# A change to a kernel

A Trainium2 kernel in raw Bass for eight cores. Each change is traced through the code before it is run; then its result is given, and at the end why.

## The inputs

From the reference program:

~~~python
D_MODEL = 1024
BATCH = 32
SEQ = 2048
DEPTH = 1
MIX_WIDTH = D_MODEL
POOL_WIDTH = MIX_WIDTH // 2
POOL_WINDOWS = (2, 4, 8, 16)
POOL_GROUPS = len(POOL_WINDOWS)
POOL_CH = POOL_WIDTH // POOL_GROUPS
SGU_WIDTH = MIX_WIDTH - POOL_WIDTH
SGU_HEADS = 4
SGU_HD = SGU_WIDTH // SGU_HEADS
CHUNK = 128
IN_COLS = POOL_WIDTH + 2 * SGU_WIDTH
D_FF = int(math.ceil((8 * D_MODEL / 3) / 256) * 256)
LN_EPS = 1e-5
DEEPNORM_ALPHA = float((2.0 * DEPTH) ** 0.25)
DEEPNORM_BETA = float((8.0 * DEPTH) ** -0.25)
kernel_name = "hybrid_pool_sgu_deepnorm_layer"
def setup_inputs(seed: int = 0) -> dict:
    key = jax.random.key(seed)
    ks = jax.random.split(key, 16)
    f32 = jnp.float32
    def nrm(k, shape, scale):
        return jax.random.normal(k, shape, f32) * scale
    return {
        "x": jax.random.normal(ks[0], (BATCH, SEQ, D_MODEL), f32),
        "w_in": nrm(ks[1], (DEPTH, D_MODEL, IN_COLS), D_MODEL ** -0.5),
        "pool_w": nrm(ks[2], (DEPTH, POOL_GROUPS, POOL_CH, POOL_CH), POOL_CH ** -0.5),
        "pool_scale": 1.0 + nrm(ks[3], (DEPTH, POOL_WIDTH), 0.1),
        "sgu_ln_g": 1.0 + nrm(ks[4], (DEPTH, SGU_WIDTH), 0.01),
        "sgu_ln_b": nrm(ks[5], (DEPTH, SGU_WIDTH), 0.01),
        "sgu_w": nrm(ks[6], (DEPTH, SGU_HEADS, CHUNK, CHUNK), CHUNK ** -0.5),
        "sgu_b": 1.0 + nrm(ks[7], (DEPTH, SGU_HEADS, CHUNK), 0.01),
        "w_out": nrm(ks[8], (DEPTH, MIX_WIDTH, D_MODEL), MIX_WIDTH ** -0.5 * DEEPNORM_BETA),
        "ln1_g": 1.0 + nrm(ks[9], (DEPTH, D_MODEL), 0.01),
        "ln1_b": nrm(ks[10], (DEPTH, D_MODEL), 0.01),
        "w_gate_up": nrm(ks[11], (DEPTH, D_MODEL, 2 * D_FF), D_MODEL ** -0.5),
        "w_down": nrm(ks[12], (DEPTH, D_FF, D_MODEL), D_FF ** -0.5 * DEEPNORM_BETA),
        "ln2_g": 1.0 + nrm(ks[13], (DEPTH, D_MODEL), 0.01),
        "ln2_b": nrm(ks[14], (DEPTH, D_MODEL), 0.01),
    }
~~~

## The kernel

This version passes the check below. Parts that the changes do not touch are left out, as marked.

~~~python
import numpy as np
from contextlib import ExitStack
import concourse.bass as bass
import concourse.mybir as mybir
from concourse.bass_utils import run_bass_kernel_spmd
F32 = mybir.dt.float32
F16 = mybir.dt.float16
AF = mybir.ActivationFunctionType
ALU = mybir.AluOpType
N_CORES = 8
D = 1024
SEQ = 2048
TOK = 4 * SEQ
T = 1024
NT = TOK // T
DFF = 2816
NJ = DFF // 128
NH = NJ // 2
ALPHA = float(2.0 ** 0.25)
# ... lines 20 to 25 left out
    def wait_ge(self, sem, value):
        if self.seen.get(sem.name, 0) < value:
            self.seen[sem.name] = value
            self.engine.wait_ge(sem, value)
SEMAPHORES = (
# ... lines 31 to 38 stand in the diff
GATE_HEAD = ((1, 0), (2, 0), (1, 1), (1, 2), (2, 1), (6, 0), (6, 1), (5, 0), (7, 0), (3, 0), (4, 0), (2, 2),
             (5, 1), (7, 1), (6, 2), (3, 1), (4, 1))
GATE_STEP = ((1, 0), (5, 1), (2, 0), (7, 1), (6, 0), (3, 1), (4, 1))
GATE_UP = GATE_HEAD + tuple((p, c - d) for c in range(3, NJ + 1) for p, d in GATE_STEP if c - d < NJ)
GATE_UP_AT = {x: i + 1 for i, x in enumerate(GATE_UP)}
N_GU = len(GATE_UP)
# ... lines 45 to 48 left out
XB = (5, 6, 7, 4)
YB = (0, 1, 2, 3)
PLAIN_BANKS = (5, 6, 7, 4, 0, 1, 2, 3)
KPARTS = ((0, 4), (4, 8), (8, 11))
# ... lines 53 to 56 left out
GATE0 = (0, 4, 1, 5, 2, 6, 3, 7)
GATE0_BANK = (0, 1, 2, 3, 0, 1, 2, 3)
FOLD_BANK = (5, 6, 7, 4, 5, 6, 7, 4)
# ... lines 60 to 74 stand in the diff
    return 2 * t + i // 4 + 1 if t + 1 < NT else 2 * t + i + 1
def n_sq1(t, b):
    return 16 * t + b + 1 - (8 if t == NT - 1 else 0)
# ... lines 78 to 85 left out
def chunk_table():
# ... lines 87 to 89 left out
        at[key] = (slot, had[slot])
    for t in range(NT):
        if t == NT - 2:
# ... lines 93 to 99 stand in the diff
        if t + 1 < NT:
            for i in range(4):
                put(("out", t + 1, i), (4 + n + i) % 7)
# ... lines 103 to 107 left out
def build_nc():
    nc = bass.Bass("TRN2", target_bir_lowering=False)
    def din(name, shape):
        return nc.dram_tensor(name, list(shape), F32, kind="ExternalInput").ap()
# ... lines 112 to 130 left out
    w_dn_d = din("w_down", [NH, 128, 4, 512])
# ... lines 132 to 134 left out
    scr_dn = nc.dram_tensor("scr_dn", [7, 128, NH * 512], F16, kind="Internal").ap()
    scr_in = nc.dram_tensor("scr_in", [6, 128, 2048], F16, kind="Internal").ap()
    scr_out = nc.dram_tensor("scr_out", [4, 128, 2048], F16, kind="Internal").ap()
    with ExitStack() as es:
        def sb(name, shape, dt):
            return es.enter_context(nc.sbuf_tensor("sb_" + name, list(shape), dt))
        aR = sb("a", [128, 2 * NJ * 512], F16)
        hT = sb("hT", [128, 7 * 2048], F16)
        H = sb("h", [128, 12, D], F32)
        M = sb("mix", [128, 8, T], F16)
        XS = sb("xs", [128, 8192], F16)
        ring = sb("ring", [128, 7 * 2048], F16)
# ... lines 147 to 151 left out
        wsT = sb("wsT", [128, 4, 128], F16)
# ... lines 153 to 157 left out
        halo = sb("halo", [128, 4, 16], F16)
# ... lines 159 to 161 left out
        stv = sb("stv", [128, 8, 12], F32)
        junk = sb("junk", [128, D], F16)
        ps = es.enter_context(nc.psum_tensor("ps", [128, 8, 512], F32))
# ... lines 165 to 177 stand in the diff
            return region[:, byte_lo // 2: byte_lo // 2 + n]
        def rw(s, lo=0, hi=2048):
            return ring[:, s * 2048 + lo: s * 2048 + hi]
        def rk4(s):
            return rw(s).rearrange("p (k c) -> p k c", k=4)
        def rk8(s):
            return rw(s).rearrange("p (k c) -> p k c", k=8)
        def gblk(j, i, n=1):
            o = (j % 4) * 3584 + i * 512
            return ring[:, o: o + n * 512]
        Xh = [XS[:, half * 4096:(half + 1) * 4096].rearrange("p (k t) -> p k t", k=8) for half in range(2)]
        A_HALF = NJ * 1024
        A11, A12, A21, A22 = 0, NH * 1024, A_HALF, A_HALF + NH * 1024
        E1 = 16384
        XP_O, XP_W, Y_O = 12288, 1280, 8192
        U_O, Z_O = A_HALF + 14336, A_HALF + 6144
# ... lines 194 to 205 left out
        def hTv(n, k0=0, k1=4):
# ... lines 207 to 211 left out
        fold = hv(hT, 20480, 4096)
        sguw32, mask32 = fv(hT, 0, 512), fv(hT, 2048, 512)
        sb16, bs32, pw32, pw16 = hv(hT, 4096, 512), fv(hT, 5120, 512), fv(hT, 7168, 512), hv(hT, 9216, 512)
# ... lines 215 to 220 left out
        def tmp(t):
            r = M2 if t == NT - 1 else XS
            return ([fv(r, q * 2048, 512) for q in range(2)], [fv(r, 4096 + q * 2048, 512) for q in range(2)],
                    [fv(r, 8192 + q * 2048, 512) for q in range(2)], [hv(r, 12288 + q * 1024, 512) for q in range(2)],
                    [hv(r, 14336 + q * 1024, 512) for q in range(2)])
        TMP = [tmp(t) for t in range(NT)]
        def a1v(j):
# ... lines 228 to 238 stand in the diff
            w = Once(e)
            def group(bank, pairs, start=True, stop=True):
                n = len(pairs)
                for i, (lhsT, rhs) in enumerate(pairs):
                    ins = e.matmul(ps[:, bank, :], lhsT=lhsT, rhs=rhs, start=start and i == 0,
# ... lines 244 to 247 left out
            def in_weights(t, i):
# ... lines 249 to 253 left out
                else:
                    s, n = CHUNK[("in", t, i)]
                    w.wait_ge(t_chunk[s], 16 * n)
            def x_half(t, half):
                if t:
                    w.wait_ge(t_x[half], 16 * t)
# ... lines 260 to 265 left out
            def v_stage(t):
                sl = [rk4(in_slot(t, i)) for i in range(2)]
                def pairs(b, k0, k1):
# ... lines 269 to 317 left out
            def setup():
# ... lines 319 to 330 left out
                for i in range(8):
                    dh, g = i // 4, i % 4
                    bank = FOLD_BANK[i]
# ... lines 334 to 341 left out
            def gate(t, k, bank):
                half, h = k // 4, k % 4
# ... lines 344 to 349 left out
            def out_stage(t):
                w.wait_ge(S["dM"], 4 * t + 4)
                for i in range(16):
                    dh, b = out_at(t, i)
# ... lines 354 to 381 left out
            def product(t, name, j):
# ... lines 383 to 406 left out
                elif name == 2:
                    if j:
                        w.wait_ge(S["ds1"], NJ * t + j)
                    elif t + 1 == NT:
                        w.wait_ge(S["ddn"], n_dd(t - 1, 27))
# ... lines 412 to 419 left out
                elif name == 7:
                    if j:
                        w.wait_ge(S["da1"], NJ * t + j)
                    elif t + 1 == NT:
                        w.wait_ge(S["ddn"], n_dd(t - 1, 23))
# ... lines 425 to 428 left out
                bank = 4 if name == 2 else 3 if name in (7, 4) else j % 3
                wv = gblk(j, blk).rearrange("p (k f) -> p k f", k=4)
                h = h_side(side)
                group(bank, [(wv[:, k, :], h[:, k, :]) for k in range(4)], name in (1, 2, 7),
                      True).then_inc(S["pgu"], 1)
            def gate_up(t):
                k = 0
                for n, (name, j) in enumerate(GATE_UP):
                    product(t, name, j)
                    c = j if name in (1, 2, 6) else j + 1
                    if n >= len(GATE_HEAD) and name in (2, 3) and t + 1 < NT and k < 8:
                        bank = 5 + (7 - k) % 3
# ... lines 441 to 444 left out
                        gate(t + 1, k, bank)
                        k += 1
                    if c == NJ and t:
                        down(t, n - (N_GU - 4))
# ... lines 449 to 478 stand in the diff
                k0, k1 = KPARTS[n // 4] if n < 12 else (0, NH)
                base = t - 1
                bank = (XB if phase in (0, 2, 4, 6) else YB)[i]
                for c in range(k0 // 4, (k1 + 3) // 4):
                    s, had = CHUNK[("dn", t, 3 * phase + c)]
                    w.wait_ge(t_chunk[s], 16 * had)
                if phase == 0:
                    src = hv(aR, A11, NH * 512)
                    w.wait_ge(S["dm1"], NJ * t + k1)
                    if k0 == 0 and i < 3:
                        w.wait_ge(S["dg1"], 8 * min(t + 2, NT))
                    elif k0 == 0:
                        w.wait_ge(S["ds1"], NJ * (t + 1))
                elif phase == 1:
                    src = hv(aR, A12, NH * 512)
                    w.wait_ge(S["dm1"], NJ * (t + 1))
                    w.wait_ge(S["al2"], NJ * (t + 1))
                    w.wait_ge(S["da1"], NJ * (t + 1))
                elif phase == 2:
                    src = hv(aR, A11, NH * 512)
                    w.wait_ge(S["das"], 24 * base + 18)
                    w.wait_ge(S["ddn"], n_dd(t, i))
                elif phase == 3:
                    src = hv(aR, A21, NH * 512)
                    if t + 2 == NT:
                        w.wait_ge(S["do"], 16 * (t + 1) + 13 + i)
                    else:
                        w.wait_ge(S["ddn"], n_dd(t, 4 + i))
                elif phase == 4:
                    src = hv(hT, E1, NH * 512)
                    w.wait_ge(S["ddn"], n_dd(t, 8 + i))
                elif phase == 5:
                    src = hv(aR, A22, NH * 512)
                    w.wait_ge(S["dm2"], NJ * (t + 1))
                    w.wait_ge(S["ddn"], n_dd(t, 12 + i))
                else:
                    src = hv(aR, A12, NH * 512)
                    w.wait_ge(S["das"], 24 * base + 24)
                    w.wait_ge(S["ddn"], n_dd(t, 16 + i))
                pairs = []
# ... lines 519 to 522 left out
                if k1 == NH:
                    ins.then_inc(S["pdn"], 1)
# ... lines 525 to 545 left out
        def act_program(e):
            w = Once(e)
            def gelu_v(t, b):
# ... lines 549 to 554 stand in the diff
            def copy_p(t, q):
                g, half = q // 2, q % 2
                w.wait_ge(S["pp"], 8 * t + q + 1)
                e.activation(out=xp[:, g, 16 + half * 512:16 + half * 512 + 512], in_=ps[:, q, :],
                             func=AF.Copy).then_inc(S["ap"], 1)
            def gelu_u(t, q, bank):
                c, half = q // 2, q % 2
                w.wait_ge(S["pu"], 8 * t + q + 1)
                e.activation(out=uv[:, c, half * 512:half * 512 + 512], in_=ps[:, bank, :],
# ... lines 564 to 576 left out
            def normalise(t, b):
                r = row1(t, b)
                w.wait_ge(S["qc1"], 2 * t + b // 4 + 1)
# ... lines 580 to 585 left out
            def copy1(t, j):
                w.wait_ge(S["pgu"], n_gu(t, 1, j))
                if j == 0:
                    w.wait_ge(S["pu"], 8 * min(t + 2, NT))
                e.activation(out=TMP[t][0][j % 2], in_=ps[:, j % 3, :], func=AF.Copy).then_inc(S["as1"], 1)
            def copy2(t, j):
                w.wait_ge(S["pgu"], n_gu(t, 6, j))
                if t or j > 1:
                    w.wait_ge(S["da1"], NJ * t + j - 1)
                e.activation(out=TMP[t][1][j % 2], in_=ps[:, j % 3, :], func=AF.Copy).then_inc(S["as2"], 1)
            def copy4(t, j):
                w.wait_ge(S["pgu"], n_gu(t, 5, j))
                if t or j > 1:
                    w.wait_ge(S["da2"], NJ * t + j - 1)
                e.activation(out=TMP[t][2][j % 2], in_=ps[:, j % 3, :], func=AF.Copy).then_inc(S["as4"], 1)
# ... lines 601 to 686 left out
        def dve_program(e):
            w = Once(e)
            def tt(out, in0, in1, op):
                return e.tensor_tensor(out=out, in0=in0, in1=in1, op=op)
# ... lines 691 to 706 left out
            def v_normal(t, b):
                w.wait_ge(S["qv2"], 4 * t + b // 2 + 1)
                e.tensor_scalar(out=zv[:, b, :], in0=gv[b % 4], scalar1=stv[:, b, 6:7], scalar2=stv[:, b, 9:10],
                                op0=ALU.subtract, op1=ALU.mult).then_inc(S["dzv"], 1)
            def pool_scan(t, g):
                odd, win = t % 2, WINDOWS[g]
                w.wait_ge(S["ap"], 8 * t + 2 * g + 2)
                w.wait_ge(S["qpad"], 4 * t + g + 1)
                w.wait_ge(S["dM"], 4 * t + g)
                if odd:
                    w.wait_ge(S["dyl"], 4 * (t // 2) + g + 1)
                e.tensor_tensor_scan(out=yv, data0=xp[:, g, 16:1040], data1=xp[:, g, 16 - win:1040 - win],
                                     initial=ylast[:, g:g + 1] if odd else 0.0, op0=ALU.add,
                                     op1=ALU.subtract).then_inc(S["dsc"], 1)
                w.wait_ge(S["dsc"], 4 * t + g + 1)
                if not odd:
                    e.tensor_copy(out=ylast[:, g:g + 1], in_=yv[:, T - 1:T]).then_inc(S["dyl"], 1)
                    w.wait_ge(S["tcw"], 16)
                    tt(yv[:, 0:16], yv[:, 0:16], cw[:, g, :], ALU.mult).then_inc(S["dcw"], 1)
            def pool_mix(t, g):
                if t % 2 == 0:
                    w.wait_ge(S["dcw"], 4 * (t // 2) + g + 1)
                e.scalar_tensor_tensor(out=M[:, g, :], in0=xp[:, g, 16:1040], scalar=-float(WINDOWS[g]), in1=yv,
                                       op0=ALU.mult, op1=ALU.add).then_inc(S["dM"], 1)
            def gate(t, k, bank):
                half, h = (k // 4, k % 4) if t else (GATE0[k] // 4, GATE0[k] % 4)
# ... lines 733 to 735 left out
                e.scalar_tensor_tensor(out=mixh(h, half).rearrange("p (q t) -> p q t", q=4),
                                       in0=ps[:, bank, :].rearrange("p (q t) -> p q t", q=4), scalar=sgT[:, h:h + 1],
                                       in1=Bsg[:, h:h + 1, :].broadcast_to([128, 4, 128]), op0=ALU.mult,
                                       op1=ALU.add).then_inc(S["dg1"], 1)
                w.wait_ge(S["dg1"], 8 * t + k + 1)
                w.wait_ge(S["au"], 8 * t + 2 * h + half + 1)
                tt(mixh(h, half), mixh(h, half), uv[:, h, half * 512:half * 512 + 512],
                   ALU.mult).then_inc(S["dg2"], 1)
            def mean1(t, b):
                r = row1(t, b)
                w.wait_ge(S["do"], 16 * t + (8 + b if t == NT - 1 else 8 * (b // 4) + b % 4 + 4) + 1)
                e.tensor_scalar(out=col(r, 2), in0=col(r, 0), scalar1=col(r, 1), scalar2=-1.0 / D, op0=ALU.add,
                                op1=ALU.mult).then_inc(S["dnm1"], 1)
# ... lines 749 to 755 stand in the diff
                    w.wait_ge(S["ddn"], n_dd(t, 24 + b))
                e.tensor_scalar(out=col(16 + b, 2), in0=col(16 + b, 0), scalar1=col(16 + b, 1), scalar2=-1.0 / D,
                                op0=ALU.add, op1=ALU.mult).then_inc(S["dnm2"], 1)
            def gain1(t, b):
# ... lines 760 to 762 left out
                e.scalar_tensor_tensor(out=hb, in0=hb, scalar=col(r, 2), in1=g1B[:], op0=ALU.add,
                                       op1=ALU.mult).then_inc(S["dx1"], 1)
            def shift1(t, b):
                hb, r = hrow(t, b), row1(t, b)
                w.wait_ge(S["tnorm"], 16 * 4)
                w.wait_ge(S["dx1"], 8 * t + b + 1)
                e.scalar_tensor_tensor(out=hb, in0=hb, scalar=col(r, 5), in1=b1B[:], op0=ALU.mult,
                                       op1=ALU.add).then_inc(S["dy1"], 1)
            def gain2(t, i):
# ... lines 772 to 775 left out
                e.scalar_tensor_tensor(out=hb, in0=hb, scalar=col(16 + b, 2), in1=g2B[:], op0=ALU.add,
                                       op1=ALU.mult).then_inc(S["dx2"], 1)
            def shift2(t, i):
                b = (4, 5, 6, 7, 0, 1, 2, 3)[i]
                hb = hrow(t, b)
                w.wait_ge(S["tnorm"], 16 * 4)
                w.wait_ge(S["qb2"], n_q2(t, i))
                w.wait_ge(S["dx2"], 8 * t + i + 1)
                e.scalar_tensor_tensor(out=hb, in0=hb, scalar=col(16 + b, 5), in1=b2B[:], op0=ALU.mult,
                                       op1=ALU.add).then_inc(S["dy2"], 1)
            def out_row(t, i):
                dh, b = out_at(t, i)
                s = row_slot(t, b)
                hh = hrow(t, b)[:, dh * 512:(dh + 1) * 512]
# ... lines 790 to 792 left out
                e.scalar_tensor_tensor(out=hh, in0=hh, scalar=ALPHA, in1=ps[:, out_bank(t, i), :], op0=ALU.mult, op1=ALU.add,
                                       accum_out=st[:, rr, dh:dh + 1]).then_inc(S["do"], 1)
            def affine(t, half):
                w.wait_ge(S["tsmall"], 16 * 8)
                w.wait_ge(S["tr%d" % half], 64 * (t + 1))
                for k in range(8):
                    v = hTv((("B11", "T3"), ("B21", "B22"))[k // 4][half], k % 4, k % 4 + 1)
                    e.tensor_scalar(out=v, in0=v, scalar1=g1T[:, k:k + 1], scalar2=b1T[:, k:k + 1], op0=ALU.mult,
                                    op1=ALU.add).then_inc(S["dA"], 1)
            def operand_sums(t, lo, hi):
                for n in range(lo, hi):
# ... lines 804 to 807 left out
                    w.wait_ge(S["dA"], 16 * t + 16)
                    if needs:
                        w.wait_ge(S["dT"], 8 * t + needs)
                    tt(hTv(out, a, a + 2), hTv(in0, a, a + 2), hTv(in1, a, a + 2),
                       ALU.subtract).then_inc(S["dT"], 1)
            def weight_sums(j):
# ... lines 814 to 816 left out
                tt(gblk(j, 3), gblk(j, 6), gblk(j, 5), ALU.add).then_inc(S["dsum"], 1)
                tt(gblk(j, 4), gblk(j, 0), gblk(j, 6), ALU.subtract).then_inc(S["dsum"], 1)
                w.wait_ge(S["dsum"], n + 1)
                tt(gblk(j, 2), gblk(j, 3), gblk(j, 0), ALU.subtract).then_inc(S["dsum"], 1)
                w.wait_ge(S["dsum"], n + 3)
                tt(gblk(j, 6), gblk(j, 1), gblk(j, 2), ALU.subtract).then_inc(S["dsum"], 1)
            def add1(t, j):
                w.wait_ge(S["as1"], NJ * t + j + 1)
                w.wait_ge(S["pgu"], n_gu(t, 2, j))
                tt(TMP[t][0][j % 2], ps[:, 4, :], TMP[t][0][j % 2], ALU.add).then_inc(S["ds1"], 1)
            def add2(t, j):
                w.wait_ge(S["as4"], NJ * t + j + 1)
                w.wait_ge(S["pgu"], n_gu(t, 7, j))
                tt(a2v(j), ps[:, 3, :], TMP[t][2][j % 2], ALU.add).then_inc(S["da2"], 1)
            def times2(t, j):
                w.wait_ge(S["da2"], NJ * t + j + 1)
                w.wait_ge(S["al2"], NJ * t + j + 1)
                tt(a2v(j), a2v(j), TMP[t][4][j % 2], ALU.mult).then_inc(S["dm2"], 1)
            def add_and_times1(t, j):
                w.wait_ge(S["as2"], NJ * t + j + 1)
# ... lines 837 to 844 stand in the diff
                tt(a1v(j), a1v(j), TMP[t][3][j % 2], ALU.mult).then_inc(S["dm1"], 1)
            def aside(t, c, part):
# ... lines 847 to 850 left out
                elif t + 1 == NT and c < 7:
                    (shift2 if part else gain2)(t - 1, c - 3)
                elif t + 1 == NT and part == 0 and c < 15:
                    (gain2 if c < 11 else shift2)(t - 1, 4 + (c - 7) % 4)
# ... lines 855 to 891 left out
            def down_row(t, phase, i):
                b, dh, first, last, bank = ((i, 0, 1, 0, XB), (i, 0, 0, 1, YB), (4 + i, 0, 1, 0, XB), (4 + i, 1, 1, 0, YB),
                                            (4 + i, 1, 0, 1, XB), (4 + i, 0, 0, 1, YB), (i, 1, 1, 1, XB))[phase]
                hh = hrow(t, b)[:, dh * 512:(dh + 1) * 512]
                w.wait_ge(S["dy1"], 8 * t + b + 1)
                w.wait_ge(S["pdn"], n_dn(t, phase, i))
                if not first:
                    w.wait_ge(S["ddn"], n_dd(t, 4 * (phase - 1) + i if phase < 5 else 8 + i))
                ins = e.scalar_tensor_tensor(out=hh, in0=hh, scalar=ALPHA if first else 1.0, in1=ps[:, bank[i], :],
# ... lines 901 to 912 stand in the diff
                def v(region, o):
                    return hv(region, o + f0 * 1024, (f1 - f0) * 512)
                if which == 0:
                    w.wait_ge(S["dm2"], NJ * (t + 1))
                    w.wait_ge(S["pgu"], N_GU * (t + 1))
                    ins = tt(v(hT, E1), v(aR, A21), v(aR, A22), ALU.add)
                elif which == 1:
                    w.wait_ge(S["dm1"], NJ * (t + 1))
                    w.wait_ge(S["das"], base + n + 1)
                    ins = tt(v(aR, A21), v(aR, A11), v(aR, A21), ALU.subtract)
                elif which == 2:
                    w.wait_ge(S["pdn"], n_dn(t, 0, 3))
                    w.wait_ge(S["das"], base + 6 + n + 1)
                    ins = tt(v(aR, A11), v(hT, E1), v(aR, A11), ALU.subtract)
                else:
                    w.wait_ge(S["pdn"], n_dn(t, 1, 3))
                    w.wait_ge(S["das"], base + 12 + n + 1)
                    ins = tt(v(aR, A12), v(aR, A12), v(aR, A11), ALU.subtract)
                ins.then_inc(S["das"], 1)
            def down(t):
                if t == 0:
# ... lines 934 to 946 stand in the diff
                        act_sum(t, which, n)
                for i in range(4):
# ... lines 949 to 991 left out
                for phase in range(4, 6):
                    for i in range(4):
                        down_row(t, phase, i)
                        if phase == 5:
                            mean2(t, i)
# ... lines 997 to 1005 left out
                if t == NT - 2:
                    for i in range(4, 8):
                        mean2(t, i)
            def out_stage(t):
                if t:
                    for i in range(4, 8):
# ... lines 1012 to 1018 stand in the diff
                    if i >= 12:
                        mean1(t, i - 8)
                    elif 4 <= i < 8:
                        mean1(t, i - 4)
            def in_stage(t):
                for b in range(8):
# ... lines 1025 to 1028 left out
                    if t == 2 and b in (5, 7):
                        shift2(0, 4 + (b - 5) // 2)
# ... lines 1031 to 1059 left out
        def pool_program(e):
            w = Once(e)
            e.memset(nhalf[:], -0.5).then_inc(S["qset"], 1)
            def v_rstd(t, p):
# ... lines 1064 to 1069 left out
                w.wait_ge(S["qv1"], 4 * t + p + 1)
                e.tensor_tensor(out=c(9), in0=c(8), in1=nhalf[:, 0:2].rearrange("p (n o) -> p n o", o=1),
                                op=ALU.pow).then_inc(S["qv2"], 1)
            def norm1(t, grp):
                r, n = row1(t, 4 * grp), 2 * t + grp + 1
                w.wait_ge(S["aq"], n_sq1(t, 4 * grp + 3))
                e.tensor_scalar(out=cols(r, 4, 4), in0=cols(r, 4, 3), scalar1=1.0 / D, scalar2=EPS, op0=ALU.mult,
                                op1=ALU.add).then_inc(S["qa1"], 1)
                w.wait_ge(S["qa1"], n)
                e.tensor_tensor(out=cols(r, 4, 5), in0=cols(r, 4, 4),
                                in1=nhalf[:, 0:4].rearrange("p (n o) -> p n o", o=1), op=ALU.pow).then_inc(S["qb1"], 1)
                w.wait_ge(S["qb1"], n)
                e.tensor_tensor(out=cols(r, 4, 6), in0=cols(r, 4, 2), in1=cols(r, 4, 5),
                                op=ALU.mult).then_inc(S["qc1"], 1)
            def norm2(t, i, n):
# ... lines 1085 to 1087 left out
                e.tensor_scalar(out=cols(r, n, 4), in0=cols(r, n, 3), scalar1=1.0 / D, scalar2=EPS, op0=ALU.mult,
                                op1=ALU.add).then_inc(S["qa2"], 1)
                w.wait_ge(S["qa2"], done)
                e.tensor_tensor(out=cols(r, n, 5), in0=cols(r, n, 4),
                                in1=nhalf[:, 0:n].rearrange("p (n o) -> p n o", o=1), op=ALU.pow).then_inc(S["qb2"], 1)
            def pads(t, g):
                w.wait_ge(S["pp"], 8 * t + 2 * g + 1)
                if t % 2:
                    w.wait_ge(S["qhalo"], 4 * (t // 2) + g + 1)
                    e.tensor_copy(out=xp[:, g, 0:16], in_=halo[:, g, :]).then_inc(S["qpad"], 1)
                else:
                    e.memset(xp[:, g, 0:16], 0.0).then_inc(S["qpad"], 1)
                    w.wait_ge(S["ap"], 8 * t + 2 * g + 2)
                    e.tensor_copy(out=halo[:, g, :], in_=xp[:, g, 1024:1040]).then_inc(S["qhalo"], 1)
# ... lines 1102 to 1106 left out
            def load_x(t, half):
                if t > 1:
                    if t == 2:
                        w.wait_ge(S["pdn"], 8 * (4 + 4 * half) + 1)
                    else:
                        w.wait_ge(S["pdn"], n_dn(t - 2, 2 + 2 * half, 0))
                    w.wait_ge(S["dm1"], NJ * (t - 1))
                    w.wait_ge(S["dm2"], NJ * (t - 1))
# ... lines 1115 to 1141 stand in the diff
                e.dma_start(out=rw(1 + k // 4, k % 4 * 512, k % 4 * 512 + 512),
                            in_=w_in_d[k // 4, :, k % 4 * 512:k % 4 * 512 + 512]).then_inc(S["tk%d" % k], 16)
                e.dma_start(out=Xh[0][:, k, :], in_=xT_d[0, 0, :, k * 512:(k + 1) * 512]).then_inc(S["tk%d" % k], 16)
# ... lines 1145 to 1149 left out
            e.dma_start(out=rw(3), in_=w_in_d[4]).then_inc(S["tw4"], 16)
            w.wait_ge(S["tx10"], 16)
            e.dma_start(out=rw(4), in_=w_in_d[5]).then_inc(S["tw5"], 16)
            w.wait_ge(S["tx11"], 16)
            e.dma_start(out=rw(5), in_=w_in_d[2]).then_inc(S["tw2"], 16)
            e.dma_start(out=sb16, in_=sbB_d).then_inc(S["tsb"], 16)
            w.wait_ge(S["tw4"], 16)
            e.dma_start(out=rw(6), in_=w_in_d[3]).then_inc(S["tw3"], 16)
# ... lines 1158 to 1163 left out
            load_x(1, 1)
# ... lines 1165 to 1167 left out
            for j in range(NJ):
                s = j % 4
                if j >= 4:
                    w.wait_ge(S["pgu"], n_gu(0, 4, j - 4))
                    w.wait_ge(t_gus[s][0], 16 * (j // 4))
                    w.wait_ge(t_gus[s][1], 16 * (j // 4))
                else:
                    for slot in COVER[s]:
                        if slot:
                            name, n = (("pv", 16), ("pv", 16), ("pp", 12), ("pp", 16), ("pu", 12), ("pu", 16))[slot - 1]
                            w.wait_ge(S[name], n)
# ... lines 1179 to 1189 stand in the diff
                    for u in range(4):
                        if s in COVER[u]:
# ... lines 1192 to 1204 stand in the diff
                        load_x(t + 2, 0)
                        load_x(t + 2, 1)
                if t == NT - 2:
# ... lines 1208 to 1214 left out
                norm2(t, 4, 4)
                if t + 2 < NT:
                    norm1(t + 1, 0)
# ... lines 1218 to 1233 stand in the diff
                    v = hT[:, o:o + 4096].rearrange("p (k t) -> p k t", k=8)
                    e.dma_start_transpose(out=v[:, :, (b % 4) * 128:(b % 4) * 128 + 128],
                                          in_=zrow(t, b)).then_inc(S["tr%d" % (b // 4)], 16)
            def load_rows(t, b):
                s = row_slot(t, b)
                if t == 0:
                    w.wait_ge(S["pp"], b + 1)
                elif t == NT - 1 and b >= 4:
                    w.wait_ge(S["dm1"], NJ * t)
                    w.wait_ge(S["dm2"], NJ * t)
                elif b >= 4:
                    w.wait_ge(t_store[s], 16 * t)
                elif t == 1:
                    w.wait_ge(S["po"], 16)
# ... lines 1248 to 1256 stand in the diff
                b = (4, 5, 6, 7, 0, 1, 2, 3)[i]
                s, r0 = row_slot(t, b), t * T + b * 128
                w.wait_ge(S["dy2"], 8 * t + i + 1)
                e.dma_start(out=out_d[r0:r0 + 128, :], in_=hrow(t, b)).then_inc(t_store[s], 16)
            def load_gate_up(t, j):
                s = j % 4
                if j >= 4:
                    w.wait_ge(S["pgu"], n_gu(t, 4, j - 4))
                elif t + 1 == NT:
                    w.wait_ge(S["pdn"], n_dn(t - 1, 5 if s < 2 else 6, 3))
# ... lines 1267 to 1275 left out
                    e.dma_start(out=gblk(j, i, n), in_=scr_gu[j, :, i * 512:(i + n) * 512]).then_inc(t_gu[s][q], 16)
            def store_gate_up(j):
                s = j % 4
# ... lines 1279 to 1284 stand in the diff
                if name == "dn":
                    w.wait_ge(S["pdn"], n_dn(t, n // 3, 3))
                else:
                    w.wait_ge(S["po"], 16 * t + 8 * (n // 2) + 8)
            def load_down(t, n):
                s = CHUNK[("dn", t, n)][0]
                phase, c = n // 3, n % 3
                if t == NT - 2 and n >= 7:
                    released(("dn", t, n))
                elif n < 7:
                    w.wait_ge(S["pgu"], n_gu(t, 4, ENDS_ON[s]))
                else:
# ... lines 1297 to 1310 stand in the diff
                    w.wait_ge(S["pdn"], n_dn(t - 1, (14 + n) // 3, 3))
                w.wait_ge(S["tsout"], 16 * 4)
                e.dma_start(out=rw(s), in_=scr_out[n]).then_inc(t_chunk[s], 16)
            def load_in(t, n):
                s = CHUNK[("in", t, n)][0]
# ... lines 1316 to 1322 stand in the diff
                e.dma_start(out=rw(s), in_=scr_in[IN_ORDER[n]]).then_inc(t_chunk[s], 16)
            e.dma_start(out=cw[:], in_=cw_d).then_inc(S["tcw"], 16)
# ... lines 1325 to 1331 left out
            for b in range(8):
                load_rows(0, b)
            for i, c in ((4, 2), (6, 3), (8, 0), (10, 1), (12, 4), (14, 5)):
# ... lines 1335 to 1339 left out
                e.dma_start(out=scr_in[c], in_=rw(1 + IN_ORDER.index(c))).then_inc(S["tsin"], 16)
# ... lines 1341 to 1347 left out
            for t in range(NT):
                for j in range(NJ):
                    if t:
                        load_gate_up(t, j)
                    if t == 0:
# ... lines 1353 to 1359 stand in the diff
                    elif t > 1 and t + 1 < NT and 13 <= j < 17:
# ... lines 1361 to 1371 stand in the diff
                            for b in range(4, 8):
                                load_rows(t + 1, b)
                        elif n == 20:
                            transposes(t + 1)
# ... lines 1376 to 1387 stand in the diff
                    for n in range(3):
                        load_in(t + 2, n)
                for b in range(4, 8):
                    load_rows(t + 1, b)
# ... lines 1392 to 1397 left out
            for s in range(12):
                w.wait_ge(t_store[s], 16 * (NT if 4 <= s < 8 else NT // 2))
# ... lines 1400 to 1467 left out
        in_maps.append(dict(shared, x=xc, xT=xT))
# ... lines 1469 to 1473 left out
~~~

## The check

Each version is built for the chip and then run in the instruction-level simulator with its race detector on. The run must end, and the outputs must be finite and agree with the reference within bounds. A version can fail by a data race, a semaphore race, a deadlock, NaN or inf, wrong values, a read of memory that it has not written, or a refusal by the build. The simulator fills memory that was never written with NaN and refuses most reads of bytes that still belong to an earlier tile.

## Change 1, to the kernel above

~~~diff
--- before.py
+++ after.py
@@ -31,8 +31,8 @@
     "pv pp pu pg pgu pdn po pset "
     "av ap au as1 as2 as4 al1 al2 aq az afold "
     "dws dpw dBsg dbs dba dzv dsc dyl dcw dM dg1 dg2 ds1 da2 dm2 da1 dm1 dT dsum ddn das dnm1 dnm2 "
-    "dx1 dy1 dx2 dy2 do dA "
-    "qset qhalo qpad qv1 qv2 qa1 qb1 qc1 qa2 qb2 qpr "
+    "dx1 dy1 dx2 dy2 do dA dpr "
+    "qset qhalo qpad qv1 qv2 qa1 qb1 qc1 qa2 qb2 "
     "tr0 tr1 tcw tsmall tsb twoutp twouts tnorm "
     "tk0 tk1 tk2 tk3 tk4 tk5 tk6 tk7 tx10 tx11 tw2 tw3 tw4 tw5 tsin tsout"
 ).split()
@@ -60,15 +60,15 @@
 LAST = tuple(("dn", NT - 2, i) for i in range(9)) + tuple(("out", NT - 1, i) for i in range(4)) + tuple(
     ("dn", NT - 2, i) for i in range(9, 21))
 LAST_SLOT = (4, 5, 6, 0, 1, 2, 3, 4, 5, 6, 0, 1, 2, 3, 0, 4, 5, 6, 1, 2, 3, 0, 4, 5, 6)
-PREP_BUF = (0, 1, 0, 1, 0, 1, 2, 0, 1, 0, 1)
-def n_prep(q, k):
-    return PREP_BUF[:k].count(q)
+PLAIN_SLOT = (4, 5, 6, 0, 1, 2, 3)
 def n_gu(t, name, j):
     return t * N_GU + GATE_UP_AT[(name, j)]
 def n_dn(t, phase, i):
     return (phase * 8 + i + 1) if t == 0 else 96 + 28 * (t - 1) + phase * 4 + i + 1
-def n_plain(chunk):
-    return 16 * ((1 if chunk % 6 == 5 else 2) + (2 if chunk >= 7 else 0))
+def n_sums(k):
+    return 16 * (k // 3 + 1)
+def n_pair(k):
+    return 16 if k == NH - 1 else 32
 def n_dd(t, i):
     return i + 1 if t == 0 else 16 + 28 * (t - 1) + i + 1
 def n_q2(t, i):
@@ -93,7 +93,7 @@
             for key, slot in zip(LAST, LAST_SLOT):
                 put(key, slot)
             continue
-        n = 21 if t else 12
+        n = 21 if t else 14
         if t:
             for i in range(21):
                 put(("dn", t, i), (4 + i) % 7)
@@ -165,13 +165,13 @@
         S = {n: es.enter_context(nc.semaphore("s_" + n)) for n in SEMAPHORES}
         def several(name, n):
             return [es.enter_context(nc.semaphore(f"s_{name}{i}")) for i in range(n)]
-        t_chunk, t_plain = several("chunk", 7), several("plain", 7)
+        t_chunk, t_plain = several("chunk", 7), several("plain", 6)
         t_gu = [several(f"gu{s}_", 2) for s in range(4)]
         t_gup = [several(f"gup{s}_", 2) for s in range(4)]
         t_gus = [several(f"gus{s}_", 2) for s in range(4)]
         t_row, t_store = several("row", 12), several("store", 12)
         t_x = several("x", 2)
-        t_prep, t_preps = several("prep", 3), several("preps", 3)
+        t_raw, t_sums = several("raw", 6), several("sums", 3)
         def fv(region, byte_lo, n):
             return region[:, byte_lo // 2: byte_lo // 2 + 2 * n].bitcast(F32)
         def hv(region, byte_lo, n):
@@ -228,11 +228,12 @@
             return hv(aR, j * 1024, 512)
         def a2v(j):
             return hv(aR, A_HALF + j * 1024, 512)
-        def prep_v(q, i, n=1):
-            if q == 2:
-                return hv(aR, 15360 + i * 1024, n * 512)
-            v = H[:, 2 * q:2 * q + 2, :].rearrange("p a c -> p (a c)").bitcast(F16)
-            return v[:, i * 512:(i + n) * 512]
+        def raw_v(k, i=0, n=4):
+            r, o = (ring, PLAIN_SLOT[k] * 2048) if k < 7 else (hT, (k - 7) * 2048)
+            return r[:, o + i * 512:o + (i + n) * 512]
+        def sums_v(k, i=0, n=4):
+            o = 8192 + (k % 3) * 2048
+            return hT[:, o + i * 512:o + (i + n) * 512]
         def mixh(h, half):
             return M[:, 4 + h, half * 512:half * 512 + 512]
         def pe_program(e):
@@ -449,30 +450,29 @@
                     elif c == NJ:
                         plain_down(n - (N_GU - 4))
             def plain_down(n):
-                chunk, b = n // 8, n % 8
-                dh, k0 = chunk // 6, (chunk % 6) * 2
+                step, q = n // 8, n % 8
+                k0 = step % 6 * 2
                 k1 = min(k0 + 2, NH)
-                s = (4 + chunk) % 7
-                bank = PLAIN_BANKS[b]
-                w.wait_ge(t_plain[s], n_plain(chunk))
-                w.wait_ge(S["dm1" if b < 4 else "dm2"], k1 + NH)
-                if chunk == 0:
-                    if b < 3:
+                half, dh = 1 - step // 6, q // 4
+                bank = PLAIN_BANKS[q]
+                w.wait_ge(t_plain[k0 // 2], n_pair(k0))
+                w.wait_ge(S["dm2" if half else "dm1"], k1 + NH)
+                if step == 0:
+                    if q < 3:
                         w.wait_ge(S["dg1"], 16)
-                    elif b == 3:
+                    elif q == 3:
                         w.wait_ge(S["ds1"], NJ)
                     else:
                         w.wait_ge(S["al2"], NJ)
                         w.wait_ge(S["da1"], NJ)
-                elif chunk == 6:
-                    w.wait_ge(S["ddn"], b + 1)
-                rv = rw(s, 0, (k1 - k0) * 1024).rearrange("p (k b c) -> p k b c", k=k1 - k0, b=2)
+                elif step == 6:
+                    w.wait_ge(S["ddn"], q + 1)
                 pairs = []
                 for k in range(k0, k1):
                     for x in range(2):
                         f = k + NH * (x if dh == 0 else 1 - x)
-                        o = (b // 4) * A_HALF + f * 1024 + (b % 4) * 256
-                        pairs.append((hv(aR, o, 128), rv[:, k - k0, x, :]))
+                        o = half * A_HALF + f * 1024 + (q % 4) * 256
+                        pairs.append((hv(aR, o, 128), raw_v(k, 2 * dh + x, 1)))
                 group(bank, pairs, k0 == 0, k1 == NH).then_inc(S["pdn"], 1)
             def down(t, n):
                 phase, i = (0, n % 4) if n < 12 else ((n - 8) // 4, n % 4)
@@ -549,6 +549,9 @@
                 w.wait_ge(S["pv"], 8 * t + b + 1)
                 if t == 1:
                     w.wait_ge(S["tsout"], 16 * 4)
+                if t == 2 and b == 0:
+                    for q in range(3):
+                        w.wait_ge(t_sums[q], n_sums(8 + (q + 1) % 3))
                 if b >= 4 or t:
                     w.wait_ge(S["dzv"], 8 * t + b - 3)
                 e.activation(out=gv[b % 4], in_=ps[:, b, :], func=AF.Gelu).then_inc(S["av"], 1)
@@ -749,7 +752,7 @@
             def mean2(t, i):
                 b = (4, 5, 6, 7, 0, 1, 2, 3)[i]
                 if t == 0:
-                    w.wait_ge(S["ddn"], 16)
+                    w.wait_ge(S["ddn"], 8 if b >= 4 else 16)
                 elif b >= 4:
                     w.wait_ge(S["ddn"], n_dd(t, 20 + b - 4))
                 else:
@@ -837,8 +840,6 @@
                 w.wait_ge(S["pgu"], n_gu(t, 4, j))
                 if j == 0 and t + 1 < NT:
                     w.wait_ge(S["qhalo"], 4 * ((t + 1) // 2 + 1))
-                if t == 1 and j == 15:
-                    w.wait_ge(t_preps[2], 16 * n_prep(2, NH))
                 tt(a1v(j), ps[:, 3, :], TMP[t][1][j % 2], ALU.add).then_inc(S["da1"], 1)
                 w.wait_ge(S["da1"], NJ * t + j + 1)
                 w.wait_ge(S["al1"], NJ * t + j + 1)
@@ -901,12 +902,24 @@
                                              op0=ALU.mult, op1=ALU.add,
                                              **({"accum_out": st[:, 16 + b, dh:dh + 1]} if last else {}))
                 ins.then_inc(S["ddn"], 1)
-            def down_plain_row(dh, b):
+            def down_plain_row(half, q):
+                b, dh = 4 * half + q % 4, q // 4
                 hh = H[:, b, dh * 512:(dh + 1) * 512]
                 w.wait_ge(S["dy1"], b + 1)
-                w.wait_ge(S["pdn"], 8 * (6 * dh + 5) + b + 1)
-                e.scalar_tensor_tensor(out=hh, in0=hh, scalar=ALPHA, in1=ps[:, PLAIN_BANKS[b], :], op0=ALU.mult,
+                w.wait_ge(S["pdn"], 8 * (6 * (1 - half) + 5) + q + 1)
+                e.scalar_tensor_tensor(out=hh, in0=hh, scalar=ALPHA, in1=ps[:, PLAIN_BANKS[q], :], op0=ALU.mult,
                                        op1=ALU.add, accum_out=st[:, 16 + b, dh:dh + 1]).then_inc(S["ddn"], 1)
+            def down_sums(k):
+                w.wait_ge(S["pgu"], N_GU)
+                w.wait_ge(t_plain[k // 2], n_pair(k))
+                if k >= 3:
+                    w.wait_ge(t_sums[k % 3], n_sums(k - 3))
+                tt(sums_v(k, 0, 1), raw_v(k, 2, 1), raw_v(k, 3, 1), ALU.subtract).then_inc(S["dpr"], 1)
+                tt(sums_v(k, 1, 1), raw_v(k, 3, 1), raw_v(k, 0, 1), ALU.subtract).then_inc(S["dpr"], 1)
+                w.wait_ge(S["dpr"], 4 * k + 2)
+                tt(sums_v(k, 2, 1), raw_v(k, 2, 1), sums_v(k, 1, 1), ALU.subtract).then_inc(S["dpr"], 1)
+                w.wait_ge(S["dpr"], 4 * k + 3)
+                tt(sums_v(k, 3, 1), raw_v(k, 1, 1), sums_v(k, 2, 1), ALU.subtract).then_inc(S["dpr"], 1)
             def act_sum(t, which, n):
                 f0, f1 = KSPLIT[n]
                 base = 24 * (t - 1)
@@ -934,13 +947,20 @@
                     for b in range(8):
                         gain1(0, b)
                         shift1(0, b)
-                    for dh in range(2):
-                        for b in range(8):
-                            down_plain_row(dh, b)
-                    for i in range(4):
-                        mean2(0, i)
+                        if b >= 2:
+                            down_sums(b - 2)
+                    for q in range(8):
+                        down_plain_row(1, q)
+                        if q >= 4:
+                            mean2(0, q - 4)
+                    for k in range(6, NH):
+                        down_sums(k)
                     for i in range(4):
                         gain2(0, i)
+                    for i in range(4):
+                        shift2(0, i)
+                    for q in range(8):
+                        down_plain_row(0, q)
                     return
                 for which in range(2):
                     for n in range(6):
@@ -1012,7 +1032,7 @@
                         mean2(t - 1, i)
                 for i in range(16):
                     out_row(t, i)
-                    if t and i < 4:
+                    if t > 1 and i < 4:
                         shift2(t - 1, i)
                     elif t and i in (5, 7, 9, 11):
                         gain2(t - 1, 4 + (i - 5) // 2)
@@ -1115,27 +1135,6 @@
                 else:
                     w.wait_ge(S["pu"], 8)
                 e.dma_start(out=XS[:, half * 4096:(half + 1) * 4096], in_=xT_d[t, half]).then_inc(t_x[half], 16)
-            def load_prep(k):
-                q = PREP_BUF[k]
-                if k < 2:
-                    w.wait_ge(t_store[2 * q], 16)
-                    w.wait_ge(t_store[2 * q + 1], 16)
-                elif n_prep(q, k) == 0:
-                    w.wait_ge(S["dM"], 4 * 3)
-                else:
-                    w.wait_ge(t_preps[q], 16 * n_prep(q, k))
-                e.dma_start(out=prep_v(q, 0, 4), in_=w_dn_d[k].rearrange("p b c -> p (b c)")).then_inc(t_prep[q], 16)
-            def sums_prep(k):
-                q = PREP_BUF[k]
-                w.wait_ge(t_prep[q], 16 * n_prep(q, k + 1))
-                for o, (out, in0, in1) in enumerate(((4, 3, 0), (5, 2, 4), (3, 2, 3), (6, 1, 5))):
-                    if o:
-                        w.wait_ge(S["qpr"], 4 * k + o)
-                    e.tensor_tensor(out=prep_v(q, out), in0=prep_v(q, in0), in1=prep_v(q, in1),
-                                    op=ALU.subtract).then_inc(S["qpr"], 1)
-                w.wait_ge(S["qpr"], 4 * k + 4)
-                e.dma_start(out=scr_dn[:, :, k * 512:(k + 1) * 512].rearrange("i p c -> p i c"),
-                            in_=prep_v(q, 0, 7).rearrange("p (i c) -> p i c", i=7)).then_inc(t_preps[q], 16)
             for k in range(8):
                 if k >= 5:
                     w.wait_ge(S["tk%d" % (k - 5)], 32)
@@ -1179,11 +1178,9 @@
                             w.wait_ge(S["tsin"], 16 * 6)
                 e.dma_start(out=gblk(j, 0, 2), in_=w_gu_d[j, :, 0:1024]).then_inc(t_gup[s][0], 16)
                 e.dma_start(out=gblk(j, 5, 2), in_=w_gu_d[j, :, 1024:2048]).then_inc(t_gup[s][1], 16)
-            for chunk in range(12):
-                dh, k0 = chunk // 6, (chunk % 6) * 2
-                k1 = min(k0 + 2, NH)
-                s = (4 + chunk) % 7
-                if chunk < 7:
+            for k in range(NH):
+                if k < 7:
+                    s = PLAIN_SLOT[k]
                     w.wait_ge(S["pgu"], n_gu(0, 4, ENDS_ON[s]))
                     if s == 5:
                         w.wait_ge(S["pgu"], n_gu(0, 4, 18))
@@ -1192,13 +1189,10 @@
                             for q in range(2):
                                 w.wait_ge(t_gus[u][q], 16 * (6 if u < 2 else 5))
                 else:
-                    w.wait_ge(S["pdn"], 8 * (chunk - 7) + 8)
-                rv = rw(s, 0, (k1 - k0) * 1024).rearrange("p (k b c) -> p k b c", k=k1 - k0, b=2)
-                for k in range(k0, k1):
-                    e.dma_start(out=rv[:, k - k0, :, :], in_=w_dn_d[k, :, 2 * dh:2 * dh + 2, :]).then_inc(t_plain[s], 16)
-                if chunk == 11:
-                    load_x(2, 0)
-                    load_x(2, 1)
+                    w.wait_ge(S["pgu"], N_GU)
+                e.dma_start(out=raw_v(k), in_=w_dn_d[k].rearrange("p b c -> p (b c)")).then_inc(t_plain[k // 2], 16)
+            load_x(2, 0)
+            load_x(2, 1)
             for t in range(NT):
                 if t:
                     if t + 2 < NT:
@@ -1218,16 +1212,14 @@
                     norm1(t + 1, 1)
                 if t + 2 < NT:
                     in_stage(t + 2)
-                if t == 0:
-                    for sums, loads in (((), (0, 1)), ((0, 1), (2, 3)), ((2, 3), (6, 4, 5)), ((4, 5, 6), (7, 8)),
-                                        ((7, 8), (9, 10)), ((9, 10), ())):
-                        for k in sums:
-                            sums_prep(k)
-                        for k in loads:
-                            load_prep(k)
         def sp_program(e):
             w = Once(e)
             def transposes(t):
+                if t == 1:
+                    w.wait_ge(S["pdn"], 96)
+                    w.wait_ge(S["dpr"], 4 * NH)
+                    for k in range(7, NH):
+                        w.wait_ge(t_raw[k // 2], n_pair(k))
                 for b in range(8):
                     w.wait_ge(S["az"], 8 * t + b + 1)
                     o = HB["B11" if b < 4 else "T3"] * 2048
@@ -1248,9 +1240,6 @@
                     w.wait_ge(S["tsout"], 16 * 4)
                 else:
                     w.wait_ge(t_store[s], 16 * (t // 2))
-                    if t == 2:
-                        w.wait_ge(t_preps[0], 16 * n_prep(0, NH))
-                        w.wait_ge(t_preps[1], 16 * n_prep(1, NH))
                 r0 = t * T + b * 128
                 e.dma_start(out=hrow(t, b), in_=x_d[r0:r0 + 128, :]).then_inc(t_row[s], 16)
             def store_rows(t, i):
@@ -1279,6 +1268,18 @@
                 for q, i, n in ((0, 0, 3), (1, 3, 4)):
                     w.wait_ge(S["dsum"], j * 4 + 3 + q)
                     e.dma_start(out=scr_gu[j, :, i * 512:(i + n) * 512], in_=gblk(j, i, n)).then_inc(t_gus[s][q], 16)
+            def store_down(k):
+                w.wait_ge(t_plain[k // 2], n_pair(k))
+                e.dma_start(out=scr_dn[0:3, :, k * 512:(k + 1) * 512].rearrange("i p c -> p i c"),
+                            in_=raw_v(k, 0, 3).rearrange("p (i c) -> p i c", i=3)).then_inc(t_raw[k // 2], 16)
+            def store_sums(k):
+                w.wait_ge(S["dpr"], 4 * k + 4)
+                e.dma_start(out=scr_dn[3:7, :, k * 512:(k + 1) * 512].rearrange("i p c -> p i c"),
+                            in_=sums_v(k).rearrange("p (i c) -> p i c", i=4)).then_inc(t_sums[k % 3], 16)
+            def plain_used(k):
+                w.wait_ge(S["pdn"], 8 * (6 + k // 2) + 8)
+                w.wait_ge(S["dpr"], 4 * k + 4)
+                w.wait_ge(t_raw[k // 2], n_pair(k))
             def released(key):
                 at = LAST.index(key)
                 name, t, n = [k for k, s in zip(LAST[:at], LAST_SLOT) if s == LAST_SLOT[at]][-1]
@@ -1297,14 +1298,15 @@
                     w.wait_ge(S["pdn"], n_dn(t, (n - 7) // 3, 3))
                 k0, k1 = KPARTS[c]
                 if t == 1:
-                    for q in range(3):
-                        w.wait_ge(t_preps[q], 16 * n_prep(q, k1))
+                    for k in range(k1):
+                        w.wait_ge(t_raw[k // 2], n_pair(k))
+                        w.wait_ge(t_sums[k % 3], n_sums(k))
                 e.dma_start(out=rw(s, 0, (k1 - k0) * 512),
                             in_=scr_dn[(0, 1, 5, 3, 4, 6, 2)[phase], :, k0 * 512:k1 * 512]).then_inc(t_chunk[s], 16)
             def load_out(t, n):
                 s = CHUNK[("out", t, n)][0]
                 if t == 1:
-                    w.wait_ge(S["pdn"], 8 * (5 + n) + 8)
+                    plain_used(n)
                 elif t == NT - 1:
                     released(("out", t, n))
                 else:
@@ -1316,7 +1318,7 @@
                 if n >= 3:
                     w.wait_ge(S["po"], 16 * (t - 1) + (12, 12, 16)[n - 3])
                 elif t == 2:
-                    w.wait_ge(S["pdn"], 8 * (9 + n) + 8)
+                    plain_used(4 + n)
                 else:
                     w.wait_ge(S["pdn"], n_dn(t - 2, 6, 3))
                 w.wait_ge(S["tsin"], 16 * 6)
@@ -1353,7 +1355,7 @@
                         store_gate_up(j)
                     if t == 0 and 8 <= j < 12:
                         load_rows(1, j - 8)
-                    elif 1 < t < NT - 1 and 17 <= j < 21:
+                    elif 0 < t < NT - 1 and 17 <= j < 21:
                         load_rows(t + 1, j - 17)
                     if t + 1 == NT and (7 <= j < 11 or 14 <= j < 18):
                         store_rows(t - 1, j - 7 if j < 11 else j - 10)
@@ -1361,11 +1363,6 @@
                         store_rows(t - 1, j - 9)
                     elif t == 1 and j < 4:
                         store_rows(0, 4 + j)
-                if t == 1:
-                    for n in range(4):
-                        load_down(1, n)
-                    for b in range(4):
-                        load_rows(2, b)
                 if t == NT - 2:
                     for n, (name, u, chunk) in enumerate(LAST):
                         if n == 7:
@@ -1376,12 +1373,21 @@
                         (load_down if name == "dn" else load_out)(u, chunk)
                     continue
                 if t:
-                    for n in range(4 if t == 1 else 0, 21):
+                    for n in range(21):
                         load_down(t, n)
                 if t + 1 == NT:
                     break
-                for n in range(4):
-                    load_out(t + 1, n)
+                if t == 0:
+                    for k in range(NH):
+                        store_down(k)
+                        if 0 < k < 8:
+                            store_sums(k - 1)
+                    for k in range(7, NH):
+                        load_out(1, k - 7)
+                        store_sums(k)
+                else:
+                    for n in range(4):
+                        load_out(t + 1, n)
                 for i in range(4):
                     store_rows(t, i)
                 if t + 2 < NT:
~~~

### Trace

1. Hunks in order.
- Names: `qpr` becomes `dpr`, so the weight sums move from Pool to DVE.
- Tables: `PREP_BUF`, `n_prep` and `n_plain` go. `PLAIN_SLOT`, `n_sums` and `n_pair` come.
- `chunk_table`: n for t = 0 goes from 12 to 14.
- Semaphores: `t_plain` 7 to 6, `t_raw` (6) and `t_sums` (3) replace `t_prep`/`t_preps`.
- Views: `raw_v` (ring slots and hT), `sums_v` (hT).
- PE `plain_down`: order becomes half 1, then half 0. Banks come from q.
- ACT `gelu_v`: waits `t_sums` at t = 2, b = 0.
- DVE `mean2`: waits `ddn` for 8 or 16. `add_and_times1` drops a `t_preps` wait.
- DVE `down_plain_row` is re-indexed, and `down_sums` is new.
- DVE `down(0)`: new order. `out_stage` does `shift2` for t > 1 only.
- Pool: prep functions go, the raw load loop is per k, and `load_x(2, *)` follows it.
- SP: waits in `transposes(1)`, `store_down`, `store_sums`, `plain_used`, changed waits in `load_down`/`load_out`/`load_in`, and a new issue order.

2. Views. `raw_v(7)` to `raw_v(10)` cover hT elements 0 to 8191. `sums_v` covers 8192 + 0, 2048 and 4096, ending at 14336, which is exactly `7 * 2048`. Ring slots 4, 5, 6, 0, 1, 2, 3 each hold 2048. Everything is in bounds, and each region is distinct.

3. Semaphore counts. `t_plain[k // 2]` receives two increments of 16, and every reader waits for `n_pair(k)` = 32, or 16 for k = 10, the full total. No partial count is awaited, so the Trainium skill's DMA page, which says that an intermediate value does not tell which bytes landed, is respected. `t_raw` follows the same scheme.
For `t_sums`, k = 0, 3, 6, 9 share index 0. `store_sums(3)` waits `dpr` 16, which needs `down_sums(3)`, which itself waits `t_sums[0]` at `n_sums(0)` = 16. One store per semaphore is in flight, so the counts are unambiguous. In `gelu_v`, q = 0, 1, 2 wait for k = 9, 10, 8, giving 64, 64, 48, the totals.

4. DVE `down_sums` operands. All four operations are fp16 SBUF to SBUF, on 128 partitions from partition 0, hence legal. For k = 0: the first two give `dpr` 1 and 2. The third waits for 2 and reads part 1. The fourth waits for 3 and reads part 2. For k = 10 the waits are 42 and 43. These same-engine read-after-write pairs all carry a semaphore.
The values also fit: stored parts 0 to 2 are raw, and parts 3 to 6 are b2−b3, b3−b0, b2−(b3−b0), b1−that. The old chain made 4 = b3−b0, 5 = b2−4, 3 = b2−b3, 6 = b1−5. The layouts match.

5. PE `plain_down`, first trips. Step 0, q = 0: k0 = 0, half = 1, dh = 0, bank 5, wait `dm2` at 2 + 11 = 13. Step 5 (k0 = 10) closes the group of half 1; its `pdn` counts are 41 to 48. `down_plain_row(1, q)` waits for 8 * 5 + q + 1 = 41 + q, which agrees. Step 6, q waits `ddn` q + 1, so bank q is drained before it restarts. Half 0 ends at `pdn` 89 to 96, and `down_plain_row(0, q)` waits 8 * 11 + q + 1, which agrees too.

6. DVE `down(0)`. The order is `gain1`/`shift1` for b = 0 to 7, with `down_sums(b - 2)` from b = 2, so k = 0 to 5. Can k = 3 to 5 stall? They need `store_sums(0)` to `store_sums(2)`, which SP issues after `store_down(1)` to `store_down(3)`. Those need `t_plain[0]`, `[0]`, `[1]` and the loads behind them, which Pool issues after `pgu` only. No cycle arises there.
Next stands
`for q in range(8): down_plain_row(1, q)` with `if q >= 4: mean2(0, q - 4)`.

7. How far has `ddn` come when the first `mean2` is reached? Trips q = 0 to 3 issue `down_plain_row(1, 0)` to `(1, 3)`, each `.then_inc(S["ddn"], 1)`: total 4. Trip q = 4 issues `down_plain_row(1, 4)`: total 5. The same trip then calls `mean2(0, 0)`. There i = 0 gives b = 4, and the branch is `if t == 0: w.wait_ge(S["ddn"], 8 if b >= 4 else 16)`. The wait is for 8.

8. Can 8 come from elsewhere? The printed increments of `ddn` are in `down_row` and `down_plain_row`, both in the DVE program. Increments 6, 7 and 8 belong to `down_plain_row(1, 5)`, `(1, 6)`, `(1, 7)`, which stand behind the wait on the same queue. The Trainium skill's PSUM page says VectorE's queue is strict FIFO, so they cannot overtake it.
Could `Once` skip the wait? It does so only if DVE already waited on `ddn` for at least 8. DVE's printed earlier uses of `ddn` waits are in `down_row` and `mean2`, which belong to later work, and any earlier wait for 8 would itself stall, as no increment precedes `down(0)`. So the wait is emitted and never met.
The old code called `mean2` only after all sixteen rows, where 16 was reachable. The per-row dependence needed at q = 4 is only on counts 1 and 5, but the wait asks for all eight.

9. What stops with it. PE step 6 passes q = 0 to 4 and then waits for `ddn` 6. Pool's `load_x(2, 1)` waits `pdn` 65 and stays. SP's `store_sums(6)` waits `dpr` 28 from `down_sums(6)`, behind the stalled DVE. Nothing feeds `ddn`.

10. Remaining places, briefly. `transposes(1)` waits `pdn` 96, `dpr` 44 and `t_raw` for k = 7 to 10, covering readers of hT below 8192; the table `HB` is left out, so whether they reach the sums area cannot be settled. `plain_used(0)` waits `pdn` 56, `dpr` 4 and `t_raw[0]`; slot 4 in `CHUNK` with n = 14 gives (4 + 14) % 7 = 4, which is `PLAIN_SLOT[0]`, consistent. `load_in(2, 0)` then takes slot (4 + 14 + 4) % 7 = 1 if that put continues the same sequence, matching `plain_used(4)`; the line is left out.

11. Weighing. The stall of step 7 needs no timing: DVE waits on its own later increments on every schedule. No printed line shows an earlier race. The forecast is that the run stops in `down(0)` at the first `mean2`, a deadlock.

Verdict before the run: it deadlocks (chance of passing: 3 in 100).

### Result

The version deadlocked.

~~~text
DeadlockException: Deadlock detected!
simulate(): machine quiescent with 5 timeline(s) still parked — deadlock:
  Core 0: DVE waits for an instruction of its own.
  Core 0: DVE is stuck at I-5726 (EventSemaphore, just before kernel.py:760): s_ddn (Sem138) is 5 and must be >= 8. DVE I-5729 (TensorScalarPtr, kernel.py:910) would add 1, but comes 3 instructions after this wait, on the same engine; 206 more instructions would add to it.
  Core 0: PL is stuck at I-11060 (EventSemaphore, just before kernel.py:1137): s_pdn (Sem105) is 53 and must be >= 65. PE I-13198 (Matmult, kernel.py:244) would add 1, but comes 4 instructions after I-13194, where PE is stuck; 238 more instructions would add to it.
  Core 0: SP is stuck at I-229 (EventSemaphore, just before kernel.py:1277): s_dpr (Sem148) is 24 and must be >= 28. DVE I-5739 (TensorTensor, kernel.py:693) would add 1, but comes 13 instructions after I-5726, where DVE is stuck; 19 more instructions would add to it.
  Core 0: ACT is stuck at I-1885 (EventSemaphore, just before kernel.py:571): s_dnm2 (Sem141) is 0 and must be >= 1. DVE I-5727 (TensorScalarPtr, kernel.py:760) would add 1, but comes 1 instruction after I-5726, where DVE is stuck; 63 more instructions would add to it.
  Core 0: PE is stuck at I-13194 (EventSemaphore, just before kernel.py:244): s_ddn (Sem138) is 5 and must be >= 6. DVE I-5729 (TensorScalarPtr, kernel.py:910) would add 1, but comes 3 instructions after I-5726, where DVE is stuck; 206 more instructions would add to it.
~~~

## Trying a fix

Steps 7 and 8 found this fault: `s_ddn` is 5 and must be >= 8, before the wait's line kernel.py:760 in `mean2(0, 0)`. At t = 0, row b of half 1 needs counts b - 3 and b + 1, so the wait must be b + 1.

~~~diff
--- before.py
+++ after.py
@@ -753,5 +753,5 @@
                 b = (4, 5, 6, 7, 0, 1, 2, 3)[i]
                 if t == 0:
-                    w.wait_ge(S["ddn"], 8 if b >= 4 else 16)
+                    w.wait_ge(S["ddn"], b + 1 if b >= 4 else 16)
                 elif b >= 4:
                     w.wait_ge(S["ddn"], n_dd(t, 20 + b - 4))
~~~

The waits become 5, 6, 7 and 8, each reached by the row just issued, and both accumulator columns are then complete. PE gets `ddn` 8, so `pdn` 65 frees Pool before `shift2(0, 0)` needs `qb2`. The remaining risk is a race that the stall hid: DMA reads of the sums area in hT against its next writers, whose order rests on left-out lines. That risk is moderate; the counts themselves close. Chance of passing: 77 in 100.

The patched version passed the check.

The run confirms that `b + 1` ends the deadlock and that the order of change 1 runs through without a reported race; it was not run on a chip. The patch cures the fault and gives up nothing. In the text before the patch, kernel.py:760 is called the wait's line; it is the line of the `TensorScalarPtr`, "just before" which the wait stands, not the wait's own line. The forecast's risk on the sums area rested on left-out lines. For b < 4 the count needed is `b + 13`; the 16 exceeds it for b = 0 to 2 and equals it for b = 3, harmlessly, since those calls follow all sixteen rows.

## Why change 1 failed

A wait on a count that only the waiting engine raises can be met only by increments that stand before it in that engine's program. The rule comes from the code and the message. Before the change, `mean2(0, i)` followed all sixteen rows, so its wait for 16 could be met. The PSUM page's strict FIFO for VectorE means a chip would hang too (not run).

The trace in hindsight. Steps 7 and 8 decided it. The parked values in the message confirm step 9: PE at `ddn` 6, Pool at `pdn` 65 with 53 reached (48 plus five groups), SP at `dpr` 28 with 24 reached. Step 6 has two false details: `store_down(1)` to `store_down(3)` wait on `t_plain[k // 2]`, which is `t_plain[0]`, `[1]`, `[1]`, not `[0]`, `[0]`, `[1]`; and Pool's loads for k < 7 do not wait on `pgu` only, since the loop also waits on `t_gus` for slots in `COVER`. Its finding that k = 3 to 5 do not stall held: `dpr` reached 24, which takes all six of the sums k = 0 to 5. Step 10 left the sums area against `HB` open, and its slot for `load_in` rested on a left-out line; the pass of the patched version, which keeps both as change 1 wrote them, shows no fault there in the simulator.

To carry over. When a consumer is moved into the loop that issues its producers on the same engine, recount the semaphore at the first call: where no other engine raises it, a wait for the loop's final total then stands before the increments that would meet it.
